# A change to a kernel

A Trainium2 kernel in Tile. Each change is traced through the code before it is run; then its result is given, and at the end why.

## The inputs

From the reference program:

~~~python
D_MODEL = 1024
BATCH = 1
SEQ = 256
DEPTH = 2
N_A_LAYERS = DEPTH // 2
N_B_LAYERS = DEPTH - N_A_LAYERS
HEAD_DIM = 64
SB_HEADS = D_MODEL // HEAD_DIM
SWA_Q_HEADS = D_MODEL // HEAD_DIM
SWA_KV_HEADS = 4
SWA_GROUP = SWA_Q_HEADS // SWA_KV_HEADS
WINDOW = 128
Q_BLOCK = 128
D_FF = 2816
ROPE_THETA = 10000.0
RMS_EPS = 1e-6
FFN_RES_SCALE = 0.5
kernel_name = "yoco_stickbreak_swa_sink_macaron"
_drawn_inputs = setup_inputs
def setup_inputs(seed: int = 0) -> dict:
    key = jax.random.key(seed)
    ks = jax.random.split(key, 20)
    f32 = jnp.float32
    def w(k, shape, fan_in):
        return jax.random.normal(k, shape, f32) * (fan_in ** -0.5)
    def gain(k, shape):
        return 1.0 + 0.02 * jax.random.normal(k, shape, f32)
    return {
        "x": jax.random.normal(ks[0], (BATCH, SEQ, D_MODEL), f32),
        "ffn1_norm": gain(ks[1], (DEPTH, D_MODEL)),
        "ffn1_w_in": w(ks[2], (DEPTH, D_MODEL, 2 * D_FF), D_MODEL),
        "ffn1_w_out": w(ks[3], (DEPTH, D_FF, D_MODEL), D_FF),
        "mix_norm": gain(ks[4], (DEPTH, D_MODEL)),
        "ffn2_norm": gain(ks[5], (DEPTH, D_MODEL)),
        "ffn2_w_in": w(ks[6], (DEPTH, D_MODEL, 2 * D_FF), D_MODEL),
        "ffn2_w_out": w(ks[7], (DEPTH, D_FF, D_MODEL), D_FF),
        "sb_w_qkv": w(ks[8], (N_A_LAYERS, D_MODEL, 3 * SB_HEADS * HEAD_DIM), D_MODEL),
        "sb_w_o": w(ks[9], (N_A_LAYERS, SB_HEADS * HEAD_DIM, D_MODEL), SB_HEADS * HEAD_DIM),
        "kv_norm": gain(ks[10], (D_MODEL,)),
        "kv_w": w(ks[11], (D_MODEL, 2 * SWA_KV_HEADS * HEAD_DIM), D_MODEL),
        "swa_w_q": w(ks[12], (N_B_LAYERS, D_MODEL, SWA_Q_HEADS * HEAD_DIM), D_MODEL),
        "swa_sinks": 0.5 * jax.random.normal(ks[13], (N_B_LAYERS, SWA_Q_HEADS), f32),
        "swa_w_o": w(ks[14], (N_B_LAYERS, SWA_Q_HEADS * HEAD_DIM, D_MODEL), SWA_Q_HEADS * HEAD_DIM),
        "final_norm": gain(ks[15], (D_MODEL,)),
    }
def setup_inputs(seed=0):
    import zlib
    import numpy as np
    out = dict(_drawn_inputs(seed))
    spreads = {}
    factors = {'ffn1_norm': 4.679,
     'mix_norm': 4.036,
     'ffn2_norm': 5.643,
     'kv_norm': 8.0,
     'swa_sinks': 31.089,
     'final_norm': 8.177}
    for name, (base, spread) in spreads.items():
        noise = np.random.default_rng([zlib.crc32(name.encode()), seed]).standard_normal(out[name].shape)
        drawn = base * np.exp(spread * noise) if base else spread * noise
        out[name] = __import__('jax').numpy.asarray(drawn.astype(out[name].dtype))
    for name, factor in factors.items():
        out[name] = (out[name] * factor).astype(out[name].dtype)
    return out
~~~

## The kernel

This version passes the check below. Parts that the changes do not touch are left out, as marked.

~~~python
from collections import deque
from contextlib import ExitStack
import heapq
import concourse.bass as bass
import concourse.tile as tile
from concourse import bass_utils, mybir
from concourse.masks import make_identity
from concourse._compat import with_exitstack
F32 = mybir.dt.float32
F32R = mybir.dt.float32r
BF16 = mybir.dt.bfloat16
AF = mybir.ActivationFunctionType
ALU = mybir.AluOpType
AX = mybir.AxisListType
P = 128
D = 1024
KD = D // P
NT = 2
S = NT * P
DFF = 2816
HD = 64
H = 16
KVH = 4
EPS = 1e-6
NEG = -1.0e30
BLOCKS = ("p", "h", "s", "s", "s", "s")
FIVE = ("h", "s", "s", "s", "s", "s")
BL = [BLOCKS, FIVE, FIVE, FIVE]
LEAD = 7000.0
LOADS = 30000.0
SUMS = 14000.0
PAIRS = 5
RAWS = 5
PIECES = 2
ADDING = 170.0
PLAIN = 330.0
BY_DMA = False
DMA3 = True
FSUMS = 5000.0
TM = 1000.0
BOOST = 10000.0
DIRECT = 6
FINES = (4, 4, 4, 4)
AFTER = 4
FIRST_T = True
C11 = True
RES = (True, True, True, True)
RES_SB = False
RES_SWA = False
RESLEAD = 8000.0
STAGE = 8000.0
ORD = "6t"
ROOTP = 3000.0
LATE = (True, True, True)
KVFIRST = True
KVLATE = 3000.0
C11_0 = False
BL_LATE = 0.0
SB_ORDER = (("p", 0), ("s", 0), ("p", 1), ("v",), ("o", 0), ("s", 1), ("p", 2), ("o", 1), ("s", 2), ("p", 3), ("o", 2), ("s", 3), ("o", 3))
WARM = 9
NEWACC = False
QROT = False
ZQ = {(1, 0): 6, (2, 0): 7, (1, 1): 3}
SPLIT_O = True
MASK_FROM = 2
EARLY = 300.0
X1 = 35
WAITM = 0
POSX = (-20000.0, 0.0)
POSR = (-3000.0, -2000.0)
QORD = (('q', 0, 1), ('q', 0, 0), ('q', 1, 0), ('q', 2, 0), ('h', 0, 0), ('h', 0, 1), ('q', 1, 1), ('h', 1, 0), ('h', 1, 1), ('q', 2, 1), ('h', 2, 0), ('q', 3, 0), ('h', 2, 1), ('q', 3, 1), ('h', 3, 0), ('h', 3, 1))
OORD = [(0, range(6), (0, 1)), (1, range(6), (1,)), (0, range(6, 8), (0, 1)), (1, range(6, 8), (1,)), (1, range(8), (0,))]
HEAD = 700.0
PASSES = 4
class Task:
    __slots__ = ("eng", "dur", "fn", "prio", "deps", "outs", "left", "ready", "start", "end", "seq", "lat")
    def __init__(self, eng, dur, fn, prio, seq, lat):
        self.lat = lat
        self.eng, self.dur, self.fn, self.prio, self.seq = eng, dur, fn, prio, seq
        self.deps, self.outs = set(), []
        self.ready, self.start, self.end = 0.0, None, None
LAT = {"PE": 230.0, "ACT": 190.0, "DVE": 180.0, "POOL": 200.0, "SP": 2000.0}
class Buf:
    def __init__(self, make, base=()):
        self.make, self.base, self.ap_, self.all = make, list(base), None, []
        self.w, self.r = {}, {}
        self.slot = None
        self.by_halves = self.fine = False
    @property
    def ap(self):
        if self.ap_ is None:
            self.ap_ = self.make()
        return self.ap_
class Plan:
    def __init__(self):
        self.tasks, self.pos = [], 0.0
    def add(self, eng, dur, fn, r=(), w=(), prio=None, lat=None):
        t = Task(eng, dur, fn, self.pos if prio is None else prio, len(self.tasks), lat)
        for b, k in r:
            if k in b.w:
                t.deps.add(b.w[k])
            else:
                t.deps.update(b.base)
        for b, k in w:
            if k in b.w:
                t.deps.add(b.w[k])
            else:
                t.deps.update(b.base)
            t.deps.update(b.r.get(k, ()))
        for b, k in r:
            b.r.setdefault(k, []).append(t)
            b.all.append(t)
        for b, k in w:
            b.w[k] = t
            b.r[k] = []
            b.all.append(t)
        t.deps.discard(t)
        self.tasks.append(t)
        return t
    def lag(self, t, o):
        return t.lat if t.lat is not None else 0.0 if o.eng == t.eng and t.eng != "SP" else LAT[t.eng]
    def listed(self, prio):
        free = {e: HEAD for e in LAT}
        wait = {e: [] for e in LAT}
        queue = {e: [] for e in LAT}
        for t in self.tasks:
            t.ready, t.left = 0.0, len(t.deps)
            if t.left == 0:
                heapq.heappush(wait[t.eng], (t.ready, t.seq, t))
        done = []
        while True:
            best = None
            for e in LAT:
                if queue[e]:
                    at = free[e]
                elif wait[e]:
                    at = max(free[e], wait[e][0][0])
                else:
                    continue
                if best is None or at < best[0]:
                    best = (at, e)
            if best is None:
                break
            at, e = best
            while wait[e] and wait[e][0][0] <= at:
                t = heapq.heappop(wait[e])[2]
                heapq.heappush(queue[e], (prio[t.seq], t.seq, t))
            t = heapq.heappop(queue[e])[2]
            t.start = at
            free[e] = at + t.dur
            t.end = at + t.dur
            done.append(t)
# ... lines 153 to 160 left out
        at, due = None, {}
# ... lines 162 to 196 left out
):
# ... lines 198 to 200 left out
    pool = ctx.enter_context(tc.tile_pool(name="sbuf", bufs=1))
# ... lines 202 to 216 left out
        def put(self, *bufs):
            for b in bufs:
                assert b.slot[0] is self
                self.free_.append((b.slot[1], b.all))
    RAW, WP, A4 = Slots("raw", RAWS, 8), Slots("w", 2 * PAIRS, 8), Slots("a", 4, 4)
# ... lines 222 to 240 left out
    def B(*bs):
        return [(b, 0) for b in bs]
# ... lines 243 to 248 left out
    ident = pool.tile([P, P], F32, name="ident")
    identb = pool.tile([P, P], BF16, name="identb")
    mhalf = pool.tile([P, 1], F32, name="mhalf")
    warm = pool.tile([P, 1], BF16, name="warm")
    nones = pool.tile([P, P], F32R, name="nones")
    ntri = pool.tile([P, P], F32R, name="ntri")
    mask_sb = pool.tile([P, P], BF16, name="mask_sb")
    mask_pre = pool.tile([P, 3 * P], BF16, name="mask_pre")
    mask_win = pool.tile([P, 3 * P], BF16, name="mask_win")
    sinks, nsinks = fixed([P, H], F32, "sinks"), fixed([P, H], F32, "nsinks")
    rp = fixed([P, NT, 4, HD], F32, "rp")
    def warm_up(n):
        for i in range(n):
            mm(ps_all[:, 5, 0:S], warm.to_broadcast([P, P]), warm.to_broadcast([P, S]), True, True)
    T("DVE", 100, lambda: DVE.memset(warm, 1.0), w=[(consts, "warm")], prio=-9e5)
    T("ACT", 1300, lambda: ACT.preload_act_table_set("silu_and_others"), w=[(consts, "tbl")], prio=-9e5)
    for i in range(2 * WARM - 8):
        T("PE", 450 if i < 8 else 245, lambda n=2: warm_up(n), r=[(consts, "warm")], w=B(banks[5]), prio=9e5 + i)
    def make_consts():
        make_identity(nc, ident)
    T("POOL", 900, make_consts, w=[(consts, "id")], prio=-8e5)
    T("DVE", 200, lambda: DVE.memset(mhalf, -0.5), w=[(consts, "mhalf")], prio=-8e5)
    def others():
        DVE.tensor_copy(out=identb, in_=ident)
        DVE.memset(onesf.ap, -1.0)
        DVE.tensor_copy(out=nones, in_=onesf.ap)
    onesf = STG.get([P, P], F32, "onesf")
    T("DVE", 700, others, r=[(consts, "id")], w=K0 + [(onesf, 0)], prio=20000)
    STG.put(onesf)
    def triangle(name, base, sign, value, dst, after):
        f = STG.get([P, P], F32, name + "_f")
        T("POOL", 200, lambda: POOL.memset(f.ap, 0.0), w=B(f), prio=after)
        T("POOL", 600, lambda: POOL.affine_select(out=f.ap, in_=f.ap, compare_op=ALU.is_ge, fill=value, base=base,
                                                  pattern=[[-sign, P]], channel_multiplier=sign), w=B(f), prio=after)
        T("DVE", 300, lambda: DVE.tensor_copy(out=dst, in_=f.ap), r=B(f), w=[(consts, name)], prio=after)
        STG.put(f)
    triangle("ntri", -1, -1, -1.0, ntri, 30000)
    triangle("msb", -1, -1, NEG, mask_sb, 30000)
    triangle("mw0", -1, -1, NEG, mask_win[:, 0:P], 60000)
    triangle("mw1", 0, 1, NEG, mask_win[:, P:2 * P], 60000)
    def before_scores():
        DVE.memset(mask_pre, 0.0)
        for i in (0, 2):
            DVE.tensor_copy(out=mask_pre[:, i * P:(i + 1) * P], in_=mask_sb)
    T("DVE", 600, before_scores, r=[(consts, "msb")], w=[(consts, "mpre")], prio=60000)
    triangle("mw2", 0, 1, NEG, mask_win[:, 2 * P:3 * P], 60000)
    ID, IDB, TRI = [(consts, "id")], K0, [(consts, "ntri"), (consts, 0)]
    MSB = [(consts, "msb"), (consts, 0)]
    MWIN = [(consts, f"mw{i}") for i in range(3)] + K0
    def dma(src, dst, nbytes, w, prio, r=()):
        T("SP", nbytes / (283.0 if prio < -8.5e5 + 50 else 375.0 if prio < -8e5 else PLAIN), lambda: nc.sync.dma_start(out=dst(), in_=src), r=r, w=w, prio=prio)
    marks = []
    def gain(vec):
        g = G4.get([P, D], F32, "gain")
        dma(vec.unsqueeze(0).to_broadcast([P, D]), lambda: g.ap, P * D * 4, B(g), plan.pos - 25000, marks)
        return g
    def load(parts, a, b, cut=2):
        raw = RAW.get([P, a, b], F32, "raw")
        for sl, src in parts:
            ks = [(raw, i) for i in range(2)]
            if cut == 2 or len(parts) > 1:
                dma(src, lambda sl=sl: raw.ap[:, :, sl], P * a * (sl.stop - sl.start) * 4, ks, plan.pos - LOADS)
            else:
                for c in range(0, a, a // cut):
                    dma(src[:, c:c + a // cut], lambda c=c: raw.ap[:, c:c + a // cut], P * (a // cut) * b * 4,
                        [(raw, c)], plan.pos + 10 * c - 8.5e5)
        raw.ab, raw.cut = (a, b), cut
        raw.fine, raw.after = 2, {}
        if cut == 4:
            raw.fine = FINES[fines[0]]
            if fines[0] == 0:
                raw.after = {k: [(xh, (0, 0))] for k in range(AFTER, 4)}
            fines[0] += 1
        return raw
    fines = [0]
    def flat(buf):
        return buf.ap.rearrange("p a b -> p (a b)")
    def split(raw, prio=None):
        prio = plan.pos - LEAD if prio is None else prio
        a, b = raw.ab
        if raw.cut == 4:
            return split_fine(raw, prio)
        hi, lo = WP.get([P, a, b], F32R, "w_hi"), WP.get([P, a, b], F32R, "w_lo")
        m = a * b // PIECES
        for j in range(PIECES):
            sl = slice(j * m, (j + 1) * m)
            ks = [j] if PIECES == 2 else [0, 1]
            rs = [2 * j, 2 * j + 1] if raw.cut == 4 else ks
            first = [(xh, (0, 0))] if raw.cut == 4 and j == 1 else []
            T("ACT", act(m), lambda sl=sl: ACT.copy(out=flat(hi)[:, sl], in_=flat(raw)[:, sl]),
              r=[(raw, i) for i in rs] + first, w=[(hi, i) for i in ks], prio=prio)
            T("DVE", dve(m), lambda sl=sl: DVE.tensor_sub(out=flat(lo)[:, sl], in0=flat(raw)[:, sl],
                                                          in1=flat(hi)[:, sl].bitcast(F32)),
              r=[(raw, i) for i in rs] + [(hi, i) for i in ks], w=[(lo, i) for i in ks], prio=prio)
        return hi, lo
    def split_fine(raw, prio):
        a, b = raw.ab
        hi, lo = WP.get([P, a, b], F32R, "w_hi"), WP.get([P, a, b], F32R, "w_lo")
        n = a // raw.fine
        for c in range(0, a, n):
            ks, at_ = range(c, c + n), [(buf, k) for buf in (hi,) for k in range(c, c + n)]
            sl = slice(c * b, (c + n) * b)
            T("ACT", act(n * b), lambda sl=sl: ACT.copy(out=flat(hi)[:, sl], in_=flat(raw)[:, sl]),
              r=[(raw, k) for k in ks] + raw.after.get(c, []), w=[(hi, k) for k in ks], prio=prio)
            T("DVE", dve(n * b), lambda sl=sl: DVE.tensor_sub(out=flat(lo)[:, sl], in0=flat(raw)[:, sl],
                                                              in1=flat(hi)[:, sl].bitcast(F32)),
              r=[(raw, k) for k in ks] + [(hi, k) for k in ks], w=[(lo, k) for k in ks], prio=prio)
        hi.fine = lo.fine = True
        return hi, lo
    def weight(parts, a, b, cut=2, keep=False):
        raw = load(parts, a, b, cut)
        w = split(raw)
        RAW.put(raw)
        return w
    def by_k(w):
        return w.rearrange("(k p) n -> p k n", p=P)
    every = slice(None)
    def step(bank, w, kk, xk, first, last, cols_=every, piece=None):
        (sh, sl), keys = xk
        hi, lo = w
        piece = kk if hi.fine else kk // 2 if piece is None else piece
        def run():
            r_h, r_l = hi.ap[:, kk, cols_], lo.ap[:, kk, cols_]
            mm(bank.ap, sh(), r_h, first, False)
            mm(bank.ap, sl(), r_h, False, False)
            mm(bank.ap, sh(), r_l, False, last)
        dense(3 * mmr(512), run, r=[(hi, piece), (lo, piece)] + keys, w=B(bank))
    def direct(bank, raw, kk, xf, first, last):
        def run():
            mm(bank.ap, xf.ap[:, kk], raw.ap[:, kk], first, last)
        dense(4 * 512 / 2.4 + 20, run, r=[(raw, kk), (xf, 0)], w=B(bank))
    def of_x(t, k):
        return ((lambda: xh.ap[:, k, ts(t)], lambda: xl.ap[:, k, ts(t)]), [(xh, (t, k // 4)), (xl, (t, k // 4))])
    def at(h, l, t, k, keys):
        return ((lambda: h.ap[:, k, ts(t)], lambda: l.ap[:, k, ts(t)]), keys)
    def four(bank, w, xs, first, last):
        for kk in range(4):
            step(bank, w, kk, xs(kk), first and kk == 0, last and kk == 3)
    def quarters(b):
        return b.ap.rearrange("p (a b) -> p a b", a=4)
    def two(ap):
        return ap.rearrange("p (i q) -> p i q", i=2)
    def transposes(bank, srcs, r, prio=None):
        def run():
            for i, s in enumerate(srcs()):
                PE.matmul(bank.ap[:, i * P:(i + 1) * P], lhsT=s, rhs=ident, start=i == 0, stop=True, is_transpose=True, skip_group_check=True)
        T("PE", 436, run, r=list(r) + ID, w=B(bank), prio=prio)
    def part_to(bank, hi, lo, n, src=None):
        src = src or (lambda: bank.ap[:, 0:n])
        T("ACT", act(n), lambda: ACT.copy(out=hi[2](), in_=src()), r=B(bank), w=[hi[0:2]])
        T("DVE", dve(n), lambda: DVE.tensor_sub(out=lo[2](), in0=src(), in1=hi[2]().bitcast(F32)),
          r=B(bank) + [hi[0:2]], w=[lo[0:2]])
    def copy_act(dst, src, n, r, w, scale=None, prio=None):
        T("ACT", act(n), lambda: ACT.copy(out=dst(), in_=src()) if scale is None else ACT.mul(out=dst(), in_=src(), mul=scale),
          r=r, w=w, prio=prio)
    sq = fixed([P, 512], BF16, "sq")
    stat = {}
    def root(t, then=None):
        if t not in stat:
            stat[t] = (tiny(2), tiny(1), tiny(1))
        ssq, base, rstd = stat[t]
        for j in range(2):
            T("ACT", act(512), lambda j=j: ACT.activation(out=sq.ap, in_=hN.ap[:, t, half(j)], func=AF.Square, scale=1.0 / 32.0,
                                                          accum_out=ssq.ap[:, j:j + 1]), r=[(hN, (t, j))], w=[(ssq, j), (sq, 0)])
        def mean():
            DVE.scalar_tensor_tensor(out=base.ap, in0=ssq.ap[:, 0:1], scalar=EPS, in1=ssq.ap[:, 1:2], op0=ALU.add, op1=ALU.add)
        def power():
            POOL.tensor_tensor(out=rstd.ap, in0=base.ap, in1=mhalf, op=ALU.pow)
        R = [(ssq, 0), (ssq, 1), (consts, "mhalf")]
        if then:
            dur, fn, r, w = then
            def run():
                mean()
                power()
                fn(rstd)
            T("DVE", 1100 + dur, run, r=R + r, w=B(base, rstd) + w)
        else:
            T("DVE", 170, mean, r=R, w=B(base))
            T("POOL", 600, power, r=B(base), w=B(rstd))
        return rstd
    def normed(t, rstd, g, pair, dh, dl, js=(0, 1)):
        for j in js:
            G = [(g, j if g.by_halves else 0)]
            xs = STG.get([P, 512], F32, "xs")
            def scaled(rstd, j=j, xs=xs):
                DVE.scalar_tensor_tensor(out=xs.ap, in0=hN.ap[:, t, half(j)], scalar=rstd.ap, in1=g.ap[:, half(j)], op0=ALU.mult, op1=ALU.mult)
            if rstd is None:
                rstds[t] = rstd = root(t, (dve(512), scaled, [(hN, (t, j))] + G, B(xs)))
            else:
                T("DVE", dve(512), lambda scaled=scaled: scaled(rstd), r=[(hN, (t, j))] + B(rstd) + G, w=B(xs))
            transposes(pair[j], lambda xs=xs: [xs.ap[:, i * P:(i + 1) * P] for i in range(4)], B(xs))
            STG.put(xs)
            view = lambda b: (lambda: b.ap[:, 4 * j:4 * j + 4, ts(t)])
            part_to(pair[j], (dh, (t, j), lambda j=j: dh.ap[:, 4 * j:4 * j + 4, ts(t)]),
                    (dl, (t, j), lambda j=j: dl.ap[:, 4 * j:4 * j + 4, ts(t)]), 512, lambda j=j: quarters(pair[j]))
    def preload(accs, scale):
        for t in range(NT):
            for j in range(2):
                T("ACT", act(512), lambda t=t, j=j: ACT.mul(out=accs[t][j].ap, in_=hN.ap[:, t, half(j)], mul=1.0 / scale),
                  r=[(hN, (t, j))], w=B(accs[t][j]), prio=plan.pos - RESLEAD)
    def add_residual(t, pair, scale, there=False):
        for j in range(2):
            if there:
                T("ACT", act(512), lambda j=j: ACT.mul(out=hN.ap[:, t, half(j)], in_=pair[j].ap, mul=scale), r=B(pair[j]), w=[(hN, (t, j))])
                continue
            T("DVE", dve(512), lambda j=j: DVE.scalar_tensor_tensor(
# ... lines 455 to 460 left out
        def put(i, b):
            T("ACT", act(512), lambda: ACT.copy(out=SH.ap[:, i].rearrange("p a b -> p (a b)"), in_=b.ap), r=B(b), w=[(SH, i)])
            T("DVE", dve(512), lambda: DVE.tensor_sub(out=SL.ap[:, i].rearrange("p a b -> p (a b)"), in0=b.ap,
                                                      in1=SH.ap[:, i].rearrange("p a b -> p (a b)").bitcast(F32)),
              r=B(b) + [(SH, i)], w=[(SL, i)])
# ... lines 466 to 492 left out
    def product(bank, raw, xs, first, last, at=0.0):
        w = split(raw)
        for kk in range(4):
            step(bank, w, kk, xs(kk), first and kk == 0, last and kk == 3)
        WP.put(*w)
    def ffn(w_in, w_out, acc, rest, finish, kv=None, blocks=BLOCKS, roots=None, ending=False, there=False, arranged=False):
# ... lines 499 to 515 left out
        def of_s(i):
            return of_sums(SH, SL, i)
# ... lines 518 to 520 left out
        def silu(dst, src, r, w, t, n=512):
            if late:
                T("ACT", act(n, True), lambda: ACT.activation(out=dst(), in_=src(), func=AF.Silu, scale=roots[t][0].ap), r=r + B(roots[t][0]) + [(consts, "tbl")], w=w)
            else:
                T("ACT", act(n), lambda: ACT.activation(out=dst(), in_=src(), func=AF.Silu), r=r + [(consts, "tbl")], w=w)
# ... lines 526 to 531 left out
        def turn(m, t, aT, nk=4):
            n = nk * P
            view = lambda b: (lambda: b.ap[:, 0:nk, ts(t)])
            def run():
                for i in range(nk):
                    PE.transpose(out=tr.ap[:, i * P:(i + 1) * P], in_=m.ap[:, i * P:(i + 1) * P], identity=ident)
            T("PE", 109 * nk, run, r=B(m) + ID, w=B(tr))
            STG.put(m)
            part_to(tr, (aT[0], t, view(aT[0])), (aT[1], t, view(aT[1])), n,
                    lambda: tr.ap[:, 0:n].rearrange("p (a b) -> p a b", a=nk))
        def new_a():
            return A4.get([P, 4, S], F32R, "aT_h"), A4.get([P, 4, S], F32R, "aT_l")
        def plain(n, c, by_t, cut=2):
            ms, aT = [None, None], new_a()
# ... lines 546 to 551 left out
            def gate(t, i, bank):
                four(bank, get(gw, 0, i), lambda kk: of_x(t, 4 * i + kk), i == 0, i == 1)
            def up(t, i, bank):
                four(bank, get(uw, 1, i), lambda kk: of_x(t, 4 * i + kk), i == 0, i == 1)
            def after_gate(t, bank):
                ms[t] = m = STG.get([P, 512], F32, "m")
                ready.append(m)
                silu(lambda: m.ap, lambda: bank.ap, B(bank), B(m), t)
            def after_up(t, bank):
                m = ms[t]
                mul(lambda: m.ap, lambda: m.ap, lambda: bank.ap, B(bank), B(m), t)
                turn(m, t, aT)
            def bank_():
                ring.append(ring.pop(0))
                return ring[-1]
            if by_t:
                for t in range(NT):
                    b = bank_()
                    for i in range(2):
                        if first and t == 0 and 4 * i < DIRECT:
                            raw = load([(slice(0, 512), col(0, i, c))], 4, 512, cut)
                            gw[i] = split(raw)
                            for kk in range(4):
                                if 4 * i + kk < DIRECT:
                                    direct(b, raw, kk, plainly[i], i == kk == 0, i == 1 and kk == 3)
                                else:
                                    step(b, gw[i], kk, of_x(0, 4 * i + kk), i == kk == 0, i == 1 and kk == 3)
                            RAW.put(raw)
                            STG.put(plainly[i])
                            continue
                        gate(t, i, b)
                        if t == 1:
                            WP.put(*gw[i])
                    after_gate(t, b)
                    b = bank_()
                    for i in range(2):
                        up(t, i, b)
                        if t == 1:
                            WP.put(*uw[i])
                    after_up(t, b)
            else:
                for f, ws, fin in ((gate, gw, after_gate), (up, uw, after_up)):
                    bs = [bank_() for _ in range(NT)]
                    for i in range(2):
                        for t in range(NT):
                            f(t, i, bs[t])
                            if i == 1:
                                fin(t, bs[t])
                        WP.put(*ws[i])
            return aT, 4
        def narrow(n, c, by_t):
            aT = new_a()
            bs = [ring.pop(0) for _ in range(NT)]
            ring.extend(bs)
            ws = [None, None]
            def part(t, i):
                if ws[i] is None:
                    ws[i] = weight([(slice(0, 256), col(0, i, c, 256)), (slice(256, 512), col(1, i, c, 256))], 4, 512)
                four(bs[t], ws[i], lambda kk: of_x(t, 4 * i + kk), i == 0, i == 1)
                if t == 1:
                    WP.put(*ws[i])
                if i == 1:
                    m = STG.get([P, 512], F32, "m")
                    silu(lambda: m.ap[:, 0:256], lambda: bs[t].ap[:, 0:256], B(bs[t]), B(m), t, 256)
                    mul(lambda: m.ap[:, 0:256], lambda: m.ap[:, 0:256], lambda: bs[t].ap[:, 256:512], B(bs[t]), B(m), t, 256)
                    turn(m, t, aT, 2)
            for t, i in ((0, 0), (0, 1), (1, 0), (1, 1)) if by_t else ((0, 0), (1, 0), (0, 1), (1, 1)):
                part(t, i)
            return aT, 2
        def strassen(n, c, between):
            a, d, b = ring
            ring[:] = [d, b, a]
            aT = new_a()
            r11, r12, r22, r21 = [load([(slice(0, 512), col(h, i, c))], 4, 512) for h, i in ((0, 0), (1, 0), (1, 1), (0, 1))]
            def stage(src, name):
                s = STG.get([P, 512], F32, name)
                T("ACT", act(512), lambda: ACT.copy(out=s.ap, in_=src.ap), r=B(src), w=B(s), prio=plan.pos - STAGE)
                return s
            def plus(s, bank):
                T("DVE", dve(512), lambda: DVE.tensor_add(out=s.ap, in0=s.ap, in1=bank.ap), r=B(bank), w=B(s))
            def mul_less(dst, a_, b_, r, w, t):
                T("DVE", dve(512), lambda: DVE.scalar_tensor_tensor(out=dst(), in0=b_(), scalar=roots[t][1].ap if late else -1.0, in1=a_(),
                                                                    op0=ALU.mult, op1=ALU.mult),
                  r=r + (B(roots[t][1]) if late else []), w=w, lat=LAT["DVE"] + TM)
            early = n == 1 and blocks[0] != "p"
            def second(c11):
                product(b, r21, lambda kk: of_x(0, 4 + kk), not c11, True)
                RAW.put(r21)
                if c11:
                    silu(lambda: s1.ap, lambda: b.ap, B(b), B(s1), 0)
                else:
                    plus(s1, b)
                    silu(lambda: s1.ap, lambda: s1.ap, [], B(s1), 0)
            def third():
                product(d, r22, of_s(3), False, True)
                RAW.put(r22)
            product(a, r11, lambda kk: of_x(0, kk), True, False)
            if C11 and not early:
                T("ACT", act(512), lambda: ACT.copy(out=b.ap, in_=a.ap), r=B(a), w=B(b), prio=plan.pos - STAGE)
                s1 = STG.get([P, 512], F32, "s1")
            else:
                s1 = stage(a, "s1")
            if early:
                second(False)
            add(r11, r12)
            product(d, r11, of_s(0), True, False)
            p5 = stage(d, "p5")
            if BY_DMA:
                fetch(r11, col(1, 1, c))
            else:
                add(r11, r22)
            if DMA3:
                fetch(r12, col(1, 1, c))
            else:
                add(r12, r22)
            if ORD[0] == "3":
                third()
            if not early:
                second(C11)
            if ORD[0] == "2":
                third()
            product(a, r11, of_s(1), False, False)
            fetch(r11, col(0, 1, c))
            u2 = stage(a, "u2")
            if ORD[0] == "6":
                third()
            plus(u2, d)
            mul_less(lambda: s1.ap, lambda: s1.ap, lambda: u2.ap, B(u2), B(s1), 0)
            STG.put(u2)
            if ORD[1] == "t":
                turn(s1, 0, aT)
            product(a, r12, of_s(2), False, False)
            RAW.put(r12)
            plus(p5, a)
            if ORD[1] != "t":
                turn(s1, 0, aT)
            between()
            product(a, r11, lambda kk: of_x(1, 4 + kk), False, True)
            RAW.put(r11)
            m = STG.get([P, 512], F32, "m")
            silu(lambda: m.ap, lambda: a.ap, B(a), B(m), 1)
            mul_less(lambda: m.ap, lambda: m.ap, lambda: p5.ap, B(p5), B(m), 1)
            STG.put(p5)
            turn(m, 1, aT)
            return aT, 4
        def of_a(aT, t, kk):
            return ((lambda: aT[0].ap[:, kk, ts(t)], lambda: aT[1].ap[:, kk, ts(t)]), [(aT[0], t), (aT[1], t)])
        def out_w(n, i):
            k = cols_[n] // P + 2 * i
            return weight([(slice(0, D), wo[:, k:k + 2, :])], 2, D)
        def last_steps(n, i, w, t, j):
            for c in range(2):
                hi, lo = w
                for kk in range(2):
                    (sh, sl), keys = of_a(outs[n][0], t, 2 * i + kk)
                    def run(c=c, kk=kk, sh=sh, sl=sl, cols=slice(512 * j + 256 * c, 512 * j + 256 * c + 256)):
                        now = ends_in[c].ap[:, 0:256]
                        mm(now, sh(), hi.ap[:, kk, cols], kk == 0, False)
                        mm(now, sl(), hi.ap[:, kk, cols], False, False)
                        mm(now, sh(), lo.ap[:, kk, cols], False, kk == 1)
                    dense(3 * mmr(256), run, r=[(hi, kk), (lo, kk)] + keys, w=B(ends_in[c]))
        def out_step(n, i, kk, w, t, j):
            step(accs[t][j], w, kk, of_a(outs[n][0], t, 2 * i + kk), n == i == kk == 0 and not there,
                 n == last and i == outs[n][1] // 2 - 1 and kk == 1, half(j), kk)
        def out(n):
            aT, nk = outs[n]
            if n == 0 and there:
                preload(accs, 0.5)
            for i in range(nk // 2):
                w = out_w(n, i)
                for t in range(NT):
                    for kk in range(2):
                        for j in range(2):
                            out_step(n, i, kk, w, t, j)
                WP.put(*w)
            A4.put(*aT)
        last = len(blocks) - 1
        cols_ = [sum(256 if b == "h" else 512 for b in blocks[:n]) for n in range(len(blocks))]
        if kv and KVFIRST:
            kv(ring, tr)
        for n, kind in enumerate(blocks):
            if kind == "s":
                outs[n] = strassen(n, cols_[n], lambda: out(n - 1) if 0 < n < last else None)
            elif kind == "p":
                outs[n] = plain(n, cols_[n], n == 0 and (FIRST_T or not first), 4 if first and n == 0 else 2)
            else:
                outs[n] = narrow(n, cols_[n], n == 0 and not first)
            if n == last - 1:
                marks[:] = [(outs[n][0][0], 1)]
            if n == 0:
                if "s" in blocks:
                    sums()
            elif n < last and kind != "s":
                out(n - 1)
            if kv and n == 1 and not KVFIRST:
                kv(ring, tr)
        S8.put(SH, SL)
        ends = [(n, i, out_w(n, i)) for n in (last - 1, last) for i in range(outs[n][1] // 2)]
        for t in range(NT):
            for js in ((0,), (1,)) if ending else ((0, 1),):
                for n, i, w in ends:
                    if ending and t == js[-1] == 1 and (n, i) == ends[-1][0:2]:
                        ends_in[:] = ring[0:2]
                        last_steps(n, i, w, t, 1)
                    else:
                        for kk in range(2):
                            for j in js:
                                out_step(n, i, kk, w, t, j)
                    if t == js[-1] == 1:
                        WP.put(*w)
            finish(t, accs[t])
        A4.put(*outs[last - 1][0], *outs[last][0])
    def twice(m):
        return m.unsqueeze(1).to_broadcast([P, 2, P])
    def out_proj(w_o, oh, ol, accs, finish, order, key, there):
        wo = by_k(w_o)
        ws = {}
        left = {}
        if there:
# ... lines 771 to 785 left out
    def stick_breaking(w_qkv, w_o, p0, others_, finish):
# ... lines 787 to 804 left out
        def values_first():
            r11, r21 = [load([(slice(0, 512), v_cols(0, i))], 4, 512) for i in range(2)]
            product(va, r11, lambda kk: of_x(0, kk), True, False)
            copy_act(v_at(0, 0), lambda: va.ap, 512, B(va), [(v, (0, 0))])
            product(ob, r21, lambda kk: of_x(0, 4 + kk), True, True)
            RAW.put(r21)
            T("DVE", dve(512), lambda: DVE.tensor_add(out=v_at(0, 0)(), in0=v_at(0, 0)(), in1=ob.ap), r=B(ob), w=[(v, (0, 0))])
            return r11
        def values_rest(r11, SH, SL):
            r12, r22 = [load([(slice(0, 512), v_cols(1, i))], 4, 512) for i in range(2)]
            xs = lambda i: of_sums(SH, SL, i)
            fetch(r11, v_cols(1, 0))
            product(ob, r11, xs(0), True, False)
            copy_act(v_at(1, 1), lambda: ob.ap, 512, B(ob), [(v, (1, 1))], -1.0)
            add(r11, r22)
            fetch(r12, v_cols(1, 1))
            product(ob, r22, xs(3), False, True)
            RAW.put(r22)
            product(va, r11, xs(1), False, False)
# ... lines 824 to 826 left out
            product(va, r12, xs(2), False, False)
            RAW.put(r12)
            v_less(1, 1, va)
            product(va, r11, lambda kk: of_x(1, 4 + kk), False, True)
            RAW.put(r11)
            copy_act(v_at(1, 0), lambda: va.ap, 512, B(va), [(v, (1, 0))])
            S8.put(SH, SL)
        held = {}
# ... lines 835 to 897 left out
        def project(ws, s, b, ps, tiles):
            hi, lo = ws[s]
            tok = slice(tiles[0] * P, (tiles[-1] + 1) * P)
            n = len(tiles) * P
            for k in range(KD):
                def run(k=k):
                    mm(two(ps.ap)[:, :, tok], hi.ap[:, k, ts(b)], xT.ap[:, k, :, tok], k == 0, False)
                    mm(ps.ap[:, tok], lo.ap[:, k, ts(b)], xh.ap[:, k, tok], False, k == KD - 1)
                dense(mmr(2 * n) + mmr(n), run, r=[(hi, k // 4), (lo, k // 4)] + [(x_, (t, k // 4)) for x_ in (xh, xl) for t in tiles], w=B(ps))
# ... lines 907 to 915 left out
        early = zp[1]
        for what, *gi in SB_ORDER:
            if what == "p":
                g, = gi
                ws = qk_weights(g)
                for b in range(2):
                    for s in range(2):
                        ps = early[s] if early else bank_()
# ... lines 924 to 928 left out
                early = None
# ... lines 930 to 955 left out
    def shared_kv(vec, other):
# ... lines 957 to 966 left out
        def scaled(raw, i):
            hi, lo = WP.get([P, 4, 512], F32R, "w_hi"), WP.get([P, 4, 512], F32R, "w_lo")
            for k in range(4):
                g_ = lambda k=k: gk.ap[:, 4 * i + k:4 * i + k + 1]
                T("ACT", act(512, True), lambda k=k, g_=g_: ACT.mul(out=hi.ap[:, k], in_=raw.ap[:, k], mul=g_()), r=[(raw, 0), (raw, 1)] + B(gk), w=[(hi, (k // 2, k))],
                  prio=plan.pos - LEAD)
                T("DVE", dve(512), lambda k=k, g_=g_: DVE.scalar_tensor_tensor(
                    out=lo.ap[:, k], in0=raw.ap[:, k], scalar=g_(), in1=hi.ap[:, k].bitcast(F32), op0=ALU.mult, op1=ALU.subtract),
                  r=[(raw, 0), (raw, 1), (hi, (k // 2, k))] + B(gk), w=[(lo, (k // 2, k))], prio=plan.pos - LEAD)
            return hi, lo
        def run(ring, tr):
# ... lines 978 to 983 left out
            for i in range(2):
                raw = load([(slice(0, 512), wv[:, 4 * i:4 * i + 4, :])], 4, 512)
                ws.append(scaled(raw, i))
                RAW.put(raw)
# ... lines 988 to 1014 left out
    def sliding_window(w_q, w_o, p0, others_, finish):
# ... lines 1016 to 1028 left out
        def queries(c, t):
# ... lines 1030 to 1038 left out
            for k in range(KD):
                (sh, sl), keys = of_x(t, k)
                def run(k=k, sh=sh, sl=sl):
                    r_h, r_l = w[0].ap[:, k], w[1].ap[:, k]
                    mm(b.ap[:, 0:256], sh(), r_h, k == 0, False)
                    mm(b.ap[:, 0:256], sl(), r_h, False, False)
                    mm(b.ap[:, 0:256], sh(), r_l, False, k == KD - 1)
# ... lines 1046 to 1190 left out
        def put(t, pair):
            if late is None:
                if t == 0:
                    g.append(gain(gs))
                add_residual(t, pair, scale, there)
                normed(t, None, g[0], pair, xh, xl)
            elif both is None:
                if t == 0:
                    g.append(gain(gs))
                if not there:
                    add_residual(t, pair, scale)
                xs = [STG.get([P, 512], F32, "xs") for _ in range(2)]
                for j in range(2):
                    src = pair[j] if there else None
                    T("DVE", dve(512), lambda j=j: DVE.scalar_tensor_tensor(
                        out=xs[j].ap, in0=pair[j].ap if there else hN.ap[:, t, half(j)], scalar=scale if there else 1.0, in1=g[0].ap[:, half(j)],
                        op0=ALU.mult, op1=ALU.mult), r=(B(pair[j]) if there else [(hN, (t, j))]) + B(g[0]), w=B(xs[j]))
                if there:
                    add_residual(t, pair, scale, True)
                for j in range(2):
                    transposes(pair[j], lambda j=j: [xs[j].ap[:, i * P:(i + 1) * P] for i in range(4)], B(xs[j]))
                    part_to(pair[j], (xh, (t, j), lambda j=j: xh.ap[:, 4 * j:4 * j + 4, ts(t)]), (xl, (t, j), lambda j=j: xl.ap[:, 4 * j:4 * j + 4, ts(t)]), 512,
                            lambda j=j: quarters(pair[j]))
                STG.put(*xs)
                later_root(t)
            else:
                (kh, kl), gcol = both[0](), both[1]
                add_residual(t, pair, scale, there)
                for j in range(2):
                    transposes(pair[j], lambda j=j: [hN.ap[:, t, (4 * j + i) * P:(4 * j + i + 1) * P] for i in range(4)], [(hN, (t, j))])
                for j in range(2):
                    at_ = plan.pos
                    part_to(pair[j], (kh, (t, j), lambda j=j: kh.ap[:, 4 * j:4 * j + 4, ts(t)]), (kl, (t, j), lambda j=j: kl.ap[:, 4 * j:4 * j + 4, ts(t)]), 512,
                            lambda j=j: quarters(pair[j]))
                    T("DVE", dve(512), lambda j=j: DVE.tensor_mul(
                        out=quarters(pair[j]), in0=quarters(pair[j]), in1=gcol.ap[:, 4 * j:4 * j + 4].unsqueeze(2).to_broadcast([P, 4, P])), r=B(gcol), w=B(pair[j]))
                    part_to(pair[j], (xh, (t, j), lambda j=j: xh.ap[:, 4 * j:4 * j + 4, ts(t)]), (xl, (t, j), lambda j=j: xl.ap[:, 4 * j:4 * j + 4, ts(t)]), 512,
                            lambda j=j: quarters(pair[j]))
                later_root(t)
            if t == 1 and g:
                G4.put(g[0])
# ... lines 1232 to 1235 left out
    for t in range(NT):
# ... lines 1237 to 1239 left out
        plan.pos = POSX[t]
# ... lines 1241 to 1247 left out
    ffn(ffn1_w_in[0], ffn1_w_out[0], (A0, A1), A2 + A3, finisher(0.5, mix_norm[0], BOOST, RES[0]), roots=roots, arranged=True, blocks=BL[0], there=RES[0])
# ... lines 1249 to 1256 left out
    ffn(ffn2_w_in[0], ffn2_w_out[0], (A0, A1), A2 + A3, finisher(0.5, ffn1_norm[1], there=RES[1], late=roots3, both=both), blocks=BL[1], there=RES[1], roots=roots2)
    ffn(ffn1_w_in[1], ffn1_w_out[1], (A0, A1), A2 + A3, finisher(0.5, mix_norm[1], there=RES[2]), there=RES[2], kv=kv, roots=roots3, blocks=BL[2])
# ... lines 1259 to 1311 left out
    ffn(ffn2_w_in[1], ffn2_w_out[1], (A0, (4, 3) if NEWACC else A1), ((2, 5) if NEWACC else A2) + A3, last, ending=True, blocks=BL[3], roots=roots4)
# ... lines 1313 to 1345 left out
~~~

## The check

Each version is built for the chip and then run in the instruction-level simulator with its race detector on. The run must end, and the outputs must be finite and agree with the reference within bounds. A version can fail by a data race, a semaphore race, a deadlock, NaN or inf, wrong values, a read of memory that it has not written, or a refusal by the build. The simulator fills memory that was never written with NaN and refuses most reads of bytes that still belong to an earlier tile. Tile gives a tile its slot at its first write; tiles of one tag take their slots in the order in which the code first writes them, while other ready work may be reordered; a deadlock over slots is found when the kernel is built.

## Change 1, to the kernel above

~~~diff
--- before.py
+++ after.py
@@ -329,6 +329,7 @@
         if raw.cut == 4:
             return split_fine(raw, prio)
         hi, lo = WP.get([P, a, b], F32R, "w_hi"), WP.get([P, a, b], F32R, "w_lo")
+        hi.raw = raw
         m = a * b // PIECES
         for j in range(PIECES):
             sl = slice(j * m, (j + 1) * m)
@@ -366,9 +367,10 @@
     def step(bank, w, kk, xk, first, last, cols_=every, piece=None):
         (sh, sl), keys = xk
         hi, lo = w
+        raw_ = hi.raw if hasattr(hi,'raw') else hi
         piece = kk if hi.fine else kk // 2 if piece is None else piece
         def run():
-            r_h, r_l = hi.ap[:, kk, cols_], lo.ap[:, kk, cols_]
+            r_h, r_l = raw_.ap[:, kk, cols_].bitcast(F32R), lo.ap[:, kk, cols_]
             mm(bank.ap, sh(), r_h, first, False)
             mm(bank.ap, sl(), r_h, False, False)
             mm(bank.ap, sh(), r_l, False, last)
~~~

### Trace

1. The diff, hunk by hunk.
   - Hunk 1, in `split`: `hi.raw = raw` attaches the raw `Buf` (F32, a "raw" slot) to the "w_hi" `Buf`. It follows the early return into `split_fine`.
   - Hunk 2, in `step`: `raw_` is `hi.raw` if present, else `hi`. `r_h` becomes `raw_.ap[:, kk, cols_].bitcast(F32R)`; `lo` is unchanged. The dependency list `r=[(hi, piece), (lo, piece)] + keys` stays.

2. Names and shapes. Is `raw` always a `Buf` of the same shape as `hi`? `split` reads `a, b = raw.ab` and allocates hi as `[P, a, b]`, so `raw.ap[:, kk, cols_]` is in bounds: kk 0..3 with 512 columns, or kk 0..1 with 1024. `split_fine` and `scaled` never set `hi.raw`; for them `hi.ap` is already F32R and the bitcast alters nothing. `Buf` has no `__slots__`, so the attribute is accepted. This closes.

3. Arithmetic alone. Before, the products were xh·hi + xl·hi + xh·lo with lo = raw − hi. Now the first two stream raw's bits as F32R. If the PE rounds raw as ACT rounds hi, the result stands; if it keeps more bits, lo is partly counted twice. The Trainium skill does not say how the PE treats unrounded F32R bits. An extra error at F32R rounding level may be small, so this alone decides nothing.

4. Operand legality. `direct` already gives the PE a raw tile, but as F32. `ntri` and `nones` hold exact values, yet pass through `DVE.tensor_copy` into F32R tiles, hinting that the builder may want a producer that writes F32R. No printed line states such a check; a refusal stays possible.

5. Who writes raw between the split and the matmul? `strassen` calls `product(a, r11, ..., True, False)`: split r11, then four steps, kk = 0..3. Next comes `add(r11, r12)`, then `product(d, r11, of_s(0), True, False)`, with no new raw buffer. Then, with `BY_DMA = False`, `add(r11, r22)`; `fetch(r12, col(1, 1, c))`; and later `fetch(r11, col(0, 1, c))`. One r11 buffer therefore carries several matrices in turn.

6. Does anything hold the add behind the four matmuls? In `Plan.add`, a writer waits for `b.w[k]` and `b.r.get(k, ())`. The readers registered on `(raw, k)` are the two ACT copies and two DVE subtractions in `split`. `step` registers hi and lo only, so the new PE read is absent from `raw.r` and `raw.all`. The plan lets the add go once the splits end. The body of `add` is left out, but its call and the reuse of r11 require r11's contents to change.

7. Would PE still be emitted first? Splits have priority `plan.pos - LEAD`, 7000 ahead, and `listed` picks per engine by priority when ready. PE is fed by a long dense stream, while ACT and DVE prepare up to five pairs. Thus r11 can be split, altered and split again while its first product still queues. `run` resolves `raw_.ap` when emitted and finds the same tile with later contents. Tile orders by emitted accesses, so it would faithfully make the matmul read the newer matrix: no race.

8. First trip with values: the matmul should use w11 with lo of w11. If the add is emitted first, `r_h` is the sum while `r_l` is w11 − hi(w11). For the middle product r11 may already hold w21's fetch. The error is a whole weight block, not rounding. The last product, `product(a, r11, lambda kk: of_x(1, 4 + kk), False, True)`, has no later in-place write, so it reads right data.

9. Slot reuse. `weight` calls `RAW.put(raw)` before the steps, and `put` hands on `b.all`, which lacks them. Can the next DMA in that slot create a cycle? Tile's release waits for all readers, the matmul included; that matmul needs hi, lo, x and its bank, none of them shown to come from the newer load. Ready work on other engines may go on past a blocked DMA. No cycle is shown, though the slot code is left out.

10. Other paths. `values_rest` repeats the pattern: `product(ob, r11, xs(0), ...)`, `add(r11, r22)`, `fetch(r11, ...)`. Three FFN lists hold four "s" blocks and one holds five, so many products are exposed. Those errors flow through the residual into the output.

11. Weighing. The strongest finding is the in-place reuse of r11 with an unregistered PE reader, under a schedule that runs preparation ahead. An operand refusal by the build would come earlier but rests on no printed rule. The forecast is finite, badly wrong output.

Verdict before the run: it gives wrong values (chance of passing: 4 in 100).

### Result

The version deadlocked.

~~~text
DeadlockException: Deadlock detected!
Tile raw_2438 (needed by I-2439, InstDMACopy from kernel.py::299) is waiting for a slot of tag 'raw2' of pool 'sbuf' (bufs=1); all of that tag's slots are held by raw_2121.
If the tiles on a line above must be live at the same time, raise bufs= for their tag or give some of them another tag.
  line 1344, in kernel: with _tile.TileContext(nc, schedule_with_timeline_sim=True) as tc:
~~~

## Trying a fix

The DMA I-2439, which first writes raw_2438, waits for slot 'raw2', still held by raw_2121. The second hunk makes the matmuls in `step` read `raw_.ap`, but their `r=` list names only `hi` and `lo`. `Plan.add` therefore leaves them out of `raw.r` and `raw.all`, so the list which `RAW.put` hands on lacks them. The plan can emit the slot's next load before those matmuls; Tile cannot release raw_2121 before its last reader, which comes later. The same omission lets `add` and `fetch` overwrite r11 too soon. The PE read must be registered under the split's key. `weight` also puts the buffer before its steps, so a step must use `hi` once the slot has a newer load; holding every raw longer could exhaust the five slots.

~~~diff
--- before.py
+++ after.py
@@ -314,4 +314,5 @@
                         [(raw, c)], plan.pos + 10 * c - 8.5e5)
         raw.ab, raw.cut = (a, b), cut
+        raw_owner[raw.slot[1]] = raw
         raw.fine, raw.after = 2, {}
         if cut == 4:
@@ -322,4 +323,5 @@
         return raw
     fines = [0]
+    raw_owner = {}
     def flat(buf):
         return buf.ap.rearrange("p a b -> p (a b)")
@@ -368,5 +370,5 @@
         (sh, sl), keys = xk
         hi, lo = w
-        raw_ = hi.raw if hasattr(hi,'raw') else hi
+        raw_ = hi.raw if hasattr(hi, 'raw') and raw_owner[hi.raw.slot[1]] is hi.raw else hi
         piece = kk if hi.fine else kk // 2 if piece is None else piece
         def run():
@@ -375,5 +377,5 @@
             mm(bank.ap, sl(), r_h, False, False)
             mm(bank.ap, sh(), r_l, False, last)
-        dense(3 * mmr(512), run, r=[(hi, piece), (lo, piece)] + keys, w=B(bank))
+        dense(3 * mmr(512), run, r=[(hi, piece), (lo, piece), (raw_, piece)] + keys, w=B(bank))
     def direct(bank, raw, kk, xf, first, last):
         def run():
~~~

Registered readers should hold both in-place writes and the next load behind the matmuls, and the owner test covers a slot reused before a later step is planned. It relies on `load` being the likely only taker of raw slots and on a hashable slot index. The larger risk was hidden by the deadlock: the build may refuse unrounded F32 bits as F32R, or the PE may keep bits that `lo` then counts twice. Chance of passing: 50 in 100.

The patched version was refused by the build.

~~~text
DOES NOT COMPILE: [INTERNAL_ERROR] [NCC_INLA001] Unhandled exception with message: === BIR verification failed ===
Reason: Instruction output is consumed by FP32r matmult I-391 but is not rounded to FP32r
Instruction: I-268
Opcode: DMACopy
Instruction Source: (DMACopy: I-268)Source Kernel "kernel:"File "kernel.py",line 299
Output index: 0
Argument AP:
Access Pattern: [[2048,128],[512,4],[1,256]]
Offset: 0
Memory Location: {raw_267}@SB<0,147104>(128x8192)#Internal DebugInfo: <raw_267||[128, 4, 512]>
[cut]
~~~

### A second try, on top of the first

The slot deadlock no longer shows; a refusal that it hid does, as the forecast feared. I-391 is an FP32r matmult that consumes raw_267, a [128, 4, 512] tile, but its producer I-268, the DMACopy from line 299, writes it without rounding to FP32r. The fault is `raw_.ap[:, kk, cols_].bitcast(F32R)` in `step`: a bitcast changes the label and rounds nothing. The rest of the message is cut. Rounding raw in place would spoil the sums that `add` forms from r11 and r12, so the raw tile has to be streamed as F32, as `direct` does, with the other operand viewed as F32 too. Then raw already contains hi + lo, and keeping the `lo` matmul would count lo twice: the two raw products must end the group. Only a step that fell back to `hi` needs three.

~~~diff
--- before.py
+++ after.py
@@ -373,5 +373,10 @@
         piece = kk if hi.fine else kk // 2 if piece is None else piece
         def run():
-            r_h, r_l = raw_.ap[:, kk, cols_].bitcast(F32R), lo.ap[:, kk, cols_]
+            if raw_ is not hi:
+                full = raw_.ap[:, kk, cols_]
+                mm(bank.ap, sh().bitcast(F32), full, first, False)
+                mm(bank.ap, sl().bitcast(F32), full, False, last)
+                return
+            r_h, r_l = hi.ap[:, kk, cols_], lo.ap[:, kk, cols_]
             mm(bank.ap, sh(), r_h, first, False)
             mm(bank.ap, sl(), r_h, False, False)
~~~

No F32R matmul reads a DMA-written tile any more, and (xh + xl) times raw in F32 covers the former three products without double counting. `direct` shows that F32 operands and a 512-column stream pass. The `last` flag moves to the second matmul. Remaining risks are the F32 view of F32R tiles as the stationary operand, `lo` tiles that nothing reads, and left-out lines that take raw slots or write raw under other keys. Chance of passing: 72 in 100.

The patched version passed the check.

The passing run confirms the two tries' patches together: the slot deadlock and the refusal are gone. The registered read and the owner test were not run apart. That `load` is the only taker of raw slots, and that `add` and `fetch` write raw under the keys that `split` uses, are guesses at left-out lines. The patch cures the faults for the check; it was not run on a chip. It gives up F32R for the raw products, and raw buffers may be overwritten or reloaded only after the registered matmuls. The `lo` tiles of `split` are still computed, though the steps that stream raw no longer use them.

## Why change 1 failed

A tile keeps its slot until all its accessors are done; that rule comes from Tile, and the plan that orders the emission has to know of every accessor. Before the change it did: the raw tile's readers in `split` were all registered, and of the weight's tiles the matmuls in `step` read only `hi` and `lo`, which stay out of `WP.put` until their steps are added.

The message does not name the last link of the cycle: the matmul that the release waits for, or PE work emitted ahead of it, would need something that comes after the load.

The second fault has its own rule, stated by the build's refusal: the output of a DMACopy from a kernel input that an FP32r matmult consumes must be rounded to FP32r. Before the change `ACT.copy` wrote `hi` as an F32R tile and gave that rounding.

On a chip. The build stops while the instructions are being ordered, so no program exists and nothing reaches a chip.

The trace in hindsight. Step 9 went wrong. It found the right place, that "`put` hands on `b.all`, which lacks them", then closed it with "No cycle is shown". It asked only whether the matmul's own operands need the newer load. It did not follow the PE's emitted order back past the load: `split` has priority `plan.pos - LEAD` and loads `plan.pos - LOADS`, both ahead of the steps, so a load can be emitted ahead of the old reader, and what that reader waits for may itself come after the load. Tiles of one tag are first written in code order, so the load cannot yield its turn within 'raw2'.

Step 4 named the second fault, a refusal for want of a producer that writes F32R, and step 11 set it aside because it "rests on no printed rule". The first try's run showed that refusal.

Steps 5 to 8 describe a hazard that the printed code allows: `add` and `fetch` change r11 in place, and the plan did not order them against the unregistered reads. No run shows the wrong values, since the build stopped first. Step 11 ranked it above the build's objections. The patched version registers the reads, which orders those writes behind them if the left-out bodies of `add` and `fetch` write under the same keys. Step 10 also has its count reversed: `BLOCKS` holds four "s" blocks and is used once, while `FIVE` holds five and is used three times; that many products are exposed still holds.

To carry over. When a change makes an instruction read another tile in a kernel that plans its own emission order, check that the read is registered on that tile before the slot's next tile is planned. If it is not, test for a slot deadlock at build before weighing stale data. Check as well that the tile's producer writes the type that the new reader needs: a bitcast rounds nothing.
